# A change to a kernel

A Trainium2 kernel in raw Bass. Each change is traced through the code before it is run; then its result is given, and at the end why.

## The inputs

From the reference program:

~~~python
D_MODEL = 1024
BATCH = 1
SEQ = 256
DEPTH = 2
DEC_BATCH = 8
DEC_SEQ = 1
PAST_LEN = 2048
PAGE_SIZE = 128
N_EVEN = (DEPTH + 1) // 2
N_ODD = DEPTH // 2
SSD_HEAD_DIM = 64
SSD_HEADS = 16
D_SSD = SSD_HEADS * SSD_HEAD_DIM
SSD_GROUPS = 4
SSD_HEADS_PER_GROUP = SSD_HEADS // SSD_GROUPS
SSD_STATE = 128
SSD_CONV = 4
SSD_CHUNK = 128
SSD_CONV_DIM = D_SSD + 2 * SSD_GROUPS * SSD_STATE
DT_MIN = 0.001
DT_MAX = 0.1
GMLP_CHUNK = 128
GMLP_GROUPS = 8
D_GMLP = D_MODEL
GMLP_GROUP_DIM = D_GMLP // GMLP_GROUPS
IN_DIM = D_SSD + SSD_CONV_DIM + SSD_HEADS + 2 * D_GMLP
MIX_DIM = D_SSD + D_GMLP
D_CONF = D_MODEL
CONF_KERNEL = 31
D_FF = 2816
N_EXPERTS = 8
TOP_K = 2
RMS_EPS = 1e-6
LN_EPS = 1e-5
kernel_name = "hybrid_ssd_gmlp_conformer_moe_step"
~~~

The reference program's inputs, by name, type and shape:

~~~text
x_prompt: float32 [1, 256, 1024]
x_sample: float32 [8, 1, 1024]
state_ssm: float32 [1, 8, 16, 64, 128]
state_ssd_conv: float32 [1, 8, 3, 2048]
state_conf_conv: float32 [1, 8, 30, 1024]
norm_mix_even: float32 [1, 1024]
w_in_even: float32 [1, 1024, 5136]
ssd_conv_w: float32 [1, 4, 2048]
ssd_conv_b: float32 [1, 2048]
ssd_dt_bias: float32 [1, 16]
ssd_a_log: float32 [1, 16]
ssd_d: float32 [1, 16]
ssd_norm: float32 [1, 1024]
gmlp_ln_g: float32 [1, 1024]
gmlp_ln_b: float32 [1, 1024]
gmlp_w_s: float32 [1, 8, 128, 128]
gmlp_b_s: float32 [1, 8, 128]
w_out_even: float32 [1, 2048, 1024]
norm_ffn_even: float32 [1, 1024]
ffn_w_gate: float32 [1, 1024, 2816]
ffn_w_up: float32 [1, 1024, 2816]
ffn_w_down: float32 [1, 2816, 1024]
norm_mix_odd: float32 [1, 1024]
conf_w1: float32 [1, 1024, 2048]
conf_b1: float32 [1, 2048]
conf_dw_w: float32 [1, 31, 1024]
conf_dw_b: float32 [1, 1024]
conf_ln_g: float32 [1, 1024]
conf_ln_b: float32 [1, 1024]
conf_w2: float32 [1, 1024, 1024]
conf_b2: float32 [1, 1024]
norm_ffn_odd: float32 [1, 1024]
moe_router: float32 [1, 1024, 8]
moe_w_gate: float32 [1, 8, 1024, 2816]
moe_w_up: float32 [1, 8, 1024, 2816]
moe_w_down: float32 [1, 8, 2816, 1024]
final_norm: float32 [1024]
~~~

## The kernel

This version passes the check below. Parts that the changes do not touch are left out, as marked.

~~~python
from contextlib import ExitStack
import concourse.bass as bass
from concourse import mybir
F32 = mybir.dt.float32
I32 = mybir.dt.int32
ALU = mybir.AluOpType
ACT = mybir.ActivationFunctionType
AX = mybir.AxisListType
P = 128
D = 1024
DC = D // P
TP = 256
TS = 8
T = TP + TS
BLK = 3
ROWS = (P, P, TS)
XBC = 16
HEADS = 16
HD = 64
GR = 4
NST = 128
FF = 2816
FC = FF // P
EXP = 8
FIRST_EXPERT = 0
SEQ_RANK = (0, 4, 1, 5, 2, 3, 6, 7)
SEQ_CAP = (96, 64, 128, 64, 96, 96, 64, 64)
REPS = {64: 1, 96: 2, 128: 2}
STATIC = 7
XROUNDS = 4
SCAT = DC // 2
PIECES = 18
RING_PIECES = 10
RING_UNITS = 34
QALL = 11 * P
HTK = (0, 2, 4, 1, 3, 5)
DBLK = ((0, 3), (3, 7), (7, 11))
THIRDS = len(DBLK)
WIDE = [P * (b1 - b0) for b0, b1 in DBLK]
UP_ORDER = (0, 4, 10)
DOWN_ORDER = (8, 14, 16)
PLACES = (0, 1, 2, 3, 4, 5, 6, 8, 7, 9) + tuple(range(RING_PIECES, PIECES))
def piece_table():
    units = [0] * PIECES
    for k, (b0, b1) in enumerate(DBLK):
        for n in list(range(UP_ORDER[k], UP_ORDER[k] + 4)) + [DOWN_ORDER[k], DOWN_ORDER[k] + 1]:
            units[n] = b1 - b0
    at, starts = 0, [0] * PIECES
    for n in PLACES:
        at = 0 if n == RING_PIECES else at
        starts[n] = at
        at += units[n]
        assert at <= RING_UNITS
    before = [range(RING_PIECES, PIECES) if n < RING_PIECES else range(RING_PIECES) for n in range(PIECES)]
    last = [max(m for m in before[n] if starts[m] < starts[n] + units[n] and starts[n] < starts[m] + units[m])
            for n in range(PIECES)]
    slots = list(range(RING_PIECES))
    for n in range(RING_PIECES, PIECES):
        slots.append(min(m for m in range(RING_PIECES) if last[m] >= n and m not in slots[RING_PIECES:]))
        assert slots[n] <= last[n]
    return units, starts, last, slots
UNITS, STARTS, LAST_OVER, PIECE_SLOT = piece_table()
PIECE_OF = {}
for _k in range(THIRDS):
    for _j in range(4):
        PIECE_OF[UP_ORDER[_k] + _j] = (("gate", "up")[_j % 2], _k, _j // 2)
    for _r in range(2):
        PIECE_OF[DOWN_ORDER[_k] + _r] = ("down", _k, _r)
EARLY = (0, 8, 1, 5, 6, 2, 3, 4, 7, 9)
EARLY_WAIT = {0: ("cg", 7), 1: ("taps", 4), 5: ("taps", 6), 6: ("taps", 7), 2: ("w2", 3), 4: ("w2", 7), 7: ("ht", 5)}
SLOT_SEMS = ("w_slot0", "mw1", "w_slot1", "w_small0", "w_slot2", "w_slot3", "mw6", "w_small1", "mw8", "w_small2")
GATE_DONE = (3, 7, 13)
UP_DONE = (4, 8, 14)
KC = 31
PE_CHUNKS = (4, 5, 6, 7)
DVE_CHUNKS = (0, 1, 2, 3)
TAPS_BETWEEN = 15
MEANS_AFTER = ((), (0, 4), (1, 5), (6, 7, 2, 3))
TG = 8
CB = 32
REPL = TP + 4 * (TG - 1)
ITEMS = 1 + EXP * XROUNDS
LOADS = FF // 256
RMS_EPS = 1e-6
LN_EPS = 1e-5
NEG_BIG = -1e30
PARAMS = (("norm_mix_even", 8), ("ssd_conv_b", 16), ("ssd_norm", 8), ("gmlp_ln_g", 8), ("gmlp_ln_b", 8),
          ("norm_ffn_even", 8), ("norm_mix_odd", 8), ("conf_b1", 16), ("conf_dw_b", 8), ("conf_ln_g", 8),
          ("conf_ln_b", 8), ("conf_b2", 8), ("norm_ffn_odd", 8))
COL = {}
for _name, _n in PARAMS:
    COL[_name] = sum(n for _, n in PARAMS[:len(COL)])
PROWS = sum(n for _, n in PARAMS)
COL["ssd_conv_w"] = 128
COL["conf_dw_w"] = 256
def psum_tiles():
    out = []
    def add(name, *drained):
        out.append((name, drained))
    for i in range(6):
        add(("xT", i), ("xT_ready", i + 1))
    add("par", ("par_ready", 2))
    add("cols", ("cols_ready", 1))
    for i in range(2):
        add(("wsT", i), ("wsT_ready", i + 1))
    add("cbufT", ("cbuf_ready", 1))
    for c in range(XBC):
        add(("xbc", c), ("raw_ready", c + 1))
    add("dtp", ("dtp_ready", 1))
    for i in range(4):
        add(("crow", i), ("crow_ready", i + 1))
    add("dt", ("dt_raw", 2))
    for c in range(DC):
        add(("v", c), ("gv_ready", c + 1))
        if c == 1:
            for i in range(2):
                add(("sBC", i), ("sbc_ready", i + 1))
            add("dtT", ("dtT_ready", 1))
            add("dtrep", ("dtrep_ready", 1))
    for c in range(DC):
        add(("u", c), ("u_ready", c + 1))
    add("cs", ("cs_ready", 1))
    for i in range(4):
        add(("xtok", i), ("xdt_ready", i + 1))
    for q in range(2):
        add(("Btok", q), ("btok_ready", q + 1))
    for i in range(2):
        add(("vrow", i), ("vrow_ready", i + 1))
    for i in range(4):
        add(("vtok", i), ("vtok_ready", i + 1))
    for g in range(DC):
        add(("mx", g), ("gout_ready", 2 * g + 2))
    for i in range(2):
        add(("prevT", i), ("prevT_ready", i + 1))
    for i in range(9):
        if i < 8:
            add(("z", i), ("z_raw", i + 1))
            add(("cb", i), ("m_ready", i + 1))
            add(("cr", i), *((("seg_ready", 4 * i + 4),) + ((("ecs_ready", i - 3),) if i >= 4 else ())))
        if i >= 1:
            add(("y", i - 1), ("y_ready", 2 * i))
    for i in range(2):
        add(("fst", i), ("fst_ready", i + 1))
    for g in range(GR):
        add(("gn", g), ("gn_read", g + 1))
    for c in range(DC):
        add(("wo", c), ("res_ready", c + 1))
    for f in range(FC):
        add(("fg", f), ("fg_scaled", f + 1))
        add(("fu", f), ("fu_scaled", f + 1))
    add("wp", ("conv_prep", 1))
    for i in range(4):
        add(("cbT", i), ("ccb_ready", i + 1))
    for c in range(DC):
        add(("fd", c), ("res_ready", 8 + c + 1))
    for c in range(DC):
        add(("cv", c), ("ca_ready", c + 1))
        add(("cg", c), ("sg_ready", c + 1))
    for n, c in enumerate(PE_CHUNKS):
        add(("taps", c), ("cc_taps", n + 1))
    for i in range(2):
        add(("crw", i), ("crw_ready", i + 1))
    for c in range(DC):
        add(("w2", c), ("res_ready", 16 + c + 1))
    for i in range(3):
        add(("ht", i), ("htok_ready", i + 1))
        if i == 0:
            add("lg", ("lg_ready", 2))
    add("rtok", ("rtok_ready", 2))
    for i in range(3, 6):
        add(("ht", i), ("htok_ready", i + 1))
    add("pos", ("pos_ready", 2))
    return out
def bank_uses():
    at = [1, 1]
    out = []
    for s in range(EXP + 1):
        cap = SEQ_CAP[min(s, EXP - 1)]
        def use(*banks):
            got = tuple(at[b - 4] if b in banks else None for b in (4, 5))
            for b in banks:
                at[b - 4] += 1
            return got
        item = {"start": tuple(at)}
        item["selT"] = use(4, 5) if s and SEQ_CAP[s - 1] == 96 else use(4)
        item["T0"] = use(4) if cap == 64 else use(4, 5)
        if s:
            item["scat"] = use(4, 5)
            for _ in range(SCAT - 1):
                use(4, 5)
        item["T1"] = use(5) if cap == 64 else use(4, 5)
        item["T2"] = use(4) if cap == 64 else use(4, 5)
        item["gather"] = use(4, 5)
        out.append(item)
    return out
USES = bank_uses()
STEP4 = USES[EXP]["start"][0] - USES[EXP - 1]["start"][0]
STEP5 = USES[EXP]["start"][1] - USES[EXP - 1]["start"][1]
XMULS = THIRDS * REPS[SEQ_CAP[EXP - 1]]
MULS = [sum(THIRDS * REPS[SEQ_CAP[k]] for k in range(s)) for s in range(EXP + 1)]
MIDS = [sum(THIRDS * (SEQ_CAP[k] == 96) for k in range(s)) for s in range(EXP + 1)]
def build(nc, i, o):
    TILES = psum_tiles()
    NUM = {name: n for n, (name, _) in enumerate(TILES)}
    RING = 7
    ctx = ExitStack()
    with ctx:
        def sb(name, cols, dt=F32, parts=P):
            return ctx.enter_context(nc.sbuf_tensor(name, [parts, cols], dt))
        sems = {}
        def sem(name):
            if name not in sems:
                sems[name] = ctx.enter_context(nc.semaphore(name))
            return sems[name]
        for _, drained in TILES:
            for s, _ in drained:
                sem(s)
        both = sb("both", 32256 + 20800)
        big = both[:, 0:32256]
        ring = big[:, 0:24576]
        sBC = big[0:TS, 25600:26624]
        bstile = big[:, 26624:27648]
        XTt = big[:, 27648:29760]
        Ht = big[:, 29760:31872]
        upper = big[:, 31872:32000]
        supper = big[:, 32000:32128]
        negm = big[:, 32128:32256]
        XT = XTt[:, :].rearrange("p (c t) -> p c t", c=DC)
        H = Ht[:, :].rearrange("p (c t) -> p c t", c=DC)
# ... lines 230 to 239 left out
        def reg(at, n):
            return region[:, at:at + n]
# ... lines 242 to 248 left out
        GV = reg(8496, DC * T).rearrange("p (c t) -> p c t", c=DC)
# ... lines 250 to 267 left out
        Z = mix[:, 0:DC, :]
        U = mix[:, DC:XBC, :]
# ... lines 270 to 275 left out
        def scr(at, n):
            return ring[:, 12288 + at:12288 + at + n]
# ... lines 278 to 294 left out
        bcd = nc.dram_tensor("sample_rows", [TS, 1024], F32).ap()
        BCS = [BCr[:, :, 0:512], BCr[:, :, 512:1024], scr(0, 1024).rearrange("p (s n) -> p s n", s=2),
               big[:, 24576:25600].rearrange("p (s n) -> p s n", s=2)]
        BC_OF = (0, 1, 3, 2, 0, 1, 0, 3)
        BC_FREE = {4: 1, 5: 2, 6: 5, 7: 3}
        BC_ALL = [16 * BC_OF.count(n) for n in range(4)]
        BC_COUNT = [16 * (BC_OF[:k].count(BC_OF[k]) + 1) for k in range(TS)]
        HT = reg(0, FC * T).rearrange("p (f t) -> p f t", f=FC)
        NPE = len(PE_CHUNKS)
# ... lines 304 to 314 left out
        CC = reg(CA0 + 8240, DC * T).rearrange("p (c t) -> p c t", c=DC)
# ... lines 316 to 321 left out
        spread = [nc.dram_tensor(f"spread{n}", [P, REPL + 3], F32).ap() for n in range(NPE)]
# ... lines 323 to 338 left out
        L = rt[:, 0:24]
# ... lines 340 to 355 left out
        NT = EXP + EXP * XROUNDS + 2
# ... lines 357 to 373 left out
        LAST_BANK = ((1, 3), (0, 2), (7, 5))
# ... lines 375 to 381 left out
        hrows = nc.dram_tensor("hrows", [T, D], F32).ap()
        psum = [ctx.enter_context(nc.psum_tensor(f"ps{b}", [P, 512], F32)) for b in range(8)]
        STAT = psum[7]
        def tile(name):
            return psum[NUM[name] % RING]
        def filled(eng, name):
            eng.wait_ge(sem("psum_full"), NUM[name] + 1)
# ... lines 389 to 393 left out
        NSM = len(small_steps)
        NBIG = len(big_steps)
        LAST_TILE = [("xbc", 4 * k + 3) for k in range(4)] + [(x, 4 * k + 3) for x in "vuz" for k in range(2)]
# ... lines 397 to 400 left out
        DMAS = {"in": 1, "out": 1, "ffn": 2, "down": 1, "conf1": 2, "conf2": 1}
        STEP = {}
# ... lines 403 to 408 left out
        REP_SEMS = [(f"w_small{n}", arrived[f"w_small{n}"]) for n in range(3)] + [(f"copied{n}", BC_ALL[n]) for n in (2, 3)]
        for n in range(3):
            arrived[f"w_small{n}"] += 64
        PIECE_SEMS = [(name, arrived.get(name, 0)) for name in SLOT_SEMS]
        def piece_cols(at):
            return both[:, 1024 * STARTS[at]:1024 * (STARTS[at] + UNITS[at])]
# ... lines 415 to 418 left out
        def wview(step):
            n, slot, _, _ = STEP[step]
            return ring[:, 4096 * slot:4096 * (slot + 1)] if n < NSM else ring[:, 6144 * slot:6144 * (slot + 1)]
# ... lines 422 to 507 left out
            def weights_of(e):
                return {"gate": i["moe_w_gate"][0, e].rearrange("a (c p) n -> p (a c) n", p=P),
                        "up": i["moe_w_up"][0, e].rearrange("a (c p) n -> p (a c) n", p=P),
                        "down": i["moe_w_down"][0, e]}
            def load_piece(of, at):
                what, k, part = PIECE_OF[at]
                b0, b1 = DBLK[k]
                if what == "down":
                    dst = piece_cols(at).rearrange("p (b n) -> p b n", b=b1 - b0)
                    first = 256 * b0 + part * WIDE[k]
                    src = of[what][:, first:first + WIDE[k], :].rearrange("a (p b) n -> p (a b) n", p=P)
                else:
                    dst = piece_cols(at).rearrange("p (c n) -> p c n", c=4)
                    src = of[what][:, 4 * part:4 * part + 4, 256 * b0:256 * b0 + 2 * WIDE[k]]
                sp.dma_start(dst, src).then_inc(sem(PIECE_SEMS[PIECE_SLOT[at]][0]), 32)
# ... lines 523 to 533 left out
                    sp.wait_ge(sem("w_used"), LAST_OVER[at] + 1)
                    load_piece(of, at)
            def expert(e, seq):
                of = weights_of(bass.ds(e, 1))
                for at in range(PIECES):
                    if at >= RING_PIECES:
                        sp.wait_ge(sem("w_used"), seq * PIECES + (LAST_OVER[at] + 1))
                    else:
                        sp.wait_ge(sem("w_used"), seq * PIECES + (LAST_OVER[at] + 1 - PIECES))
                    load_piece(of, at)
            first_expert()
            sp.wait_ge(sem("ord_ready"), 1)
            def chosen(s):
                return sp.value_load(tint[0:1, s], min_val=0, max_val=EXP - 1)
# ... lines 548 to 563 left out
        def _(pool):
            g = nc.gpsimd
            order = [0]
            def then(ins):
                order[0] += 1
                ins.then_inc(sem("pool_step"), 1)
                pool.wait_ge(sem("pool_step"), order[0])
# ... lines 571 to 598 left out
            def load_state(b):
                pool.dma_start(st[:, b % 4], sdram[:, b]).then_inc(sem(f"st_loaded{b % 4}"), 16)
# ... lines 601 to 605 left out
            def decay(b):
                pool.wait_ge(sem(f"st_loaded{b % 4}"), 16 * (b // 4 + 1))
                s = st[:, b % 4]
                g.tensor_tensor(s, s, bc(drv[:, :, 8 + b], 2, [P, DC, NST]), ALU.mult).then_inc(sem("st_decayed"), 1)
# ... lines 610 to 632 left out
            for s in range(EXP):
                g.memset(seqr[:, s:s + 1], float(SEQ_RANK[s])).then_inc(sem("route_const"), 1)
                g.memset(capv[:, s:s + 1], float(SEQ_CAP[s])).then_inc(sem("route_const"), 1)
            g.iota(iota32, pattern=[[0, 4], [1, P // 4]], base=64, channel_multiplier=0,
                   allow_small_or_imprecise_dtypes=True).then_inc(sem("route_const"), 1)
# ... lines 638 to 652 left out
            def fetch_rows(s, t):
                cap = SEQ_CAP[min(s + 1, EXP - 1)]
                pool.wait_ge(sem("rows_known"), t + (s + 1))
                if s:
                    pool.wait_ge(sem("t_full5"), t * STEP5 + (USES[s - 1]["gather"][1] + 1))
                pool.sem_inc(sem("fetch_turn"), 1)
                pool.indirect_dma_start(
                    out=xrow[0:cap, :], out_offset=None, in_=hrows[:, :],
                    in_offset=bass.IndirectOffsetOnAxis(ap=rowidx[0:cap, 0:1], axis=0)).then_inc(sem("rows_loaded"), 16)
            pool.wait_ge(sem("crw_stored"), 32)
            pool.wait_ge(sem("hrows_stored"), 48)
            for s in range(STATIC):
                fetch_rows(s, 0)
            pool.wait_ge(sem("rounds_ready"), 1)
            items = pool.value_load(tint[0:1, 0:1], min_val=1, max_val=ITEMS)
            with pool.Fori(0, items) as t:
                fetch_rows(STATIC, t)
            for b in range(4):
                pool.wait_ge(sem(f"st_stored{b}"), 32)
# ... lines 672 to 676 left out
        def _(act):
# ... lines 678 to 682 left out
            def square(k, c, SQ):
                if k == 0:
                    act.wait_ge(sem("xT_ready"), 6)
                else:
                    act.wait_ge(sem("res_ready"), 8 * (k - 1) + c + 1)
                a.activation(SQ[:, c, :], (accT if k == 3 else XT)[:, c, :], ACT.Square).then_inc(sem("sq_ready"), 1)
            def load_root_table():
                a.activation(eps[:, 2:3], eps[:, 0:1], ACT.Sqrt)
            def root(name, e):
                act.wait_ge(sem("stat_full"), STATS.index(name) + 1)
                a.activation(rstd[:, :], STAT[:, 0:T], ACT.Sqrt, scale=1.0 / D, bias=eps[:, e:e + 1]).then_inc(
                    sem("stat_read"), 1)
# ... lines 695 to 736 left out
            def sample_bc(k):
                if k == 0:
                    act.wait_ge(sem("x_loaded"), 64)
                if k >= 4:
                    act.wait_ge(sem("sy_mul"), BC_FREE[k])
                act.dma_start(BCS[BC_OF[k]], bcd[k:k + 1, :].rearrange("a (s n) -> a s n", s=2).broadcast_to(
                    [P, 2, 512])).then_inc(sem(f"copied{BC_OF[k]}"), 16)
# ... lines 744 to 839 left out
            def replicate(n):
                c = PE_CHUNKS[n]
                act.wait_ge(sem("ca_ready"), c + 1)
                if n >= 2:
                    act.wait_ge(sem(REP_SEMS[n - 2][0]), REP_SEMS[n - 2][1] + 64)
                act.dma_start(spread[n], ca[:, c, 0:REPL + 3]).then_inc(sem(f"copied{n % 2}"), 16)
# ... lines 846 to 897 left out
            def moe_xg(cap, n4):
                act.wait_ge(sem("t_full4"), n4 + 1)
                a.activation(xg[:, 0:4, 0:cap], psum[4][:, 0:4 * cap].rearrange("p (c j) -> p c j", c=4),
                             ACT.Copy).then_inc(sem("t_free4"), 1)
            def moe_item(s, t):
                cap = SEQ_CAP[s]
                reps = REPS[cap]
                used = PIECES * s + t * PIECES
                def silu(k):
                    if cap == 96:
                        act.wait_ge(sem("mid_gate"), MIDS[s] + k + 1)
                    else:
                        act.wait_ge(sem("w_used"), used + GATE_DONE[k])
                    for r in range(reps):
                        n = MULS[s] + reps * k + r
                        if s == STATIC and not k:
                            act.wait_ge(sem("moe_mul"), t * XMULS + n)
                        elif n >= 2:
                            act.wait_ge(sem("moe_mul"), t * XMULS + (n - 1))
                        if cap == 96 and r:
                            act.wait_ge(sem("w_used"), used + UP_DONE[k])
                            ins = a.activation(sgm[n % 2][64:128, 0:WIDE[k]], psum[2 + k % 2][0:64, 0:WIDE[k]],
                                               ACT.Silu)
                        else:
                            ins = a.activation(sgm[n % 2][:, 0:WIDE[k]], psum[r if reps == 2 else k % 2][:, 0:WIDE[k]],
                                               ACT.Silu)
                        ins.then_inc(sem("moe_silu"), 1)
                def columns(k):
                    b0, b1 = DBLK[k]
                    n4, n5 = USES[s][f"T{k}"]
                    nb = b1 - b0
                    if n4 is not None:
                        act.wait_ge(sem("t_full4"), t * STEP4 + (n4 + 1))
                        src = psum[4][:, 0:P * nb]
                        if cap == P:
                            a.activation(hT128[:, b0:b1, 0, :], src.rearrange("p (b j) -> p b j", b=nb), ACT.Copy).then_inc(
                                sem("t_free4"), 1)
                        else:
                            a.activation(hTt[:, P * b0:P * b1], src, ACT.Copy).then_inc(sem("t_free4"), 1)
                    if n5 is not None:
                        act.wait_ge(sem("t_full5"), t * STEP5 + (n5 + 1))
                        src = psum[5][:, 0:P * nb]
                        if cap == 96:
                            a.activation(hTt[:, 1408 + 64 * b0:1408 + 64 * b1], psum[5][:, 0:64 * nb], ACT.Copy).then_inc(
                                sem("t_free5"), 1)
                        elif cap == P:
                            a.activation(hT128[:, b0:b1, 1, :], src.rearrange("p (b j) -> p b j", b=nb), ACT.Copy).then_inc(
                                sem("t_free5"), 1)
                        else:
                            a.activation(hTt[:, P * b0:P * b1], src, ACT.Copy).then_inc(sem("t_free5"), 1)
                for k in range(THIRDS):
                    silu(k)
                    columns(k)
                moe_xg(SEQ_CAP[min(s + 1, EXP - 1)], t * STEP4 + USES[s]["gather"][0])
                act.wait_ge(sem("w_used"), used + PIECES)
                n = 64 if cap == 64 else P
                a.activation(ysb[0:n, 0:512], psum[6][0:n, :], ACT.Copy).then_inc(sem("ysb_lo"), 1)
            moe_xg(SEQ_CAP[0], 0)
            act.wait_ge(sem("gate_diff"), 1)
            a.activation(gt12[:, 0:3], v12[:, 0:3], ACT.Exp).then_inc(sem("gate_exp"), 1)
            for s in range(STATIC):
                moe_item(s, 0)
            act.wait_ge(sem("rounds_ready"), 1)
            items = act.value_load(tint[0:1, 0:1], min_val=1, max_val=ITEMS)
            with act.Fori(0, items) as t:
                moe_item(STATIC, t)
            load_root_table()
            for k in range(BLK):
# ... lines 966 to 975 left out
        def _(dve):
            v = nc.vector
            order = [0]
            def then(ins):
                order[0] += 1
                ins.then_inc(sem("dve_step"), 1)
                dve.wait_ge(sem("dve_step"), order[0])
            def after(ins):
                order[0] += 1
                ins.then_inc(sem("dve_step"), 1)
            def reach():
                dve.wait_ge(sem("dve_step"), order[0])
            def col(name, c):
                return par[:, COL[name] + c:COL[name] + c + 1]
            def norm(k, gain):
                dve.wait_ge(sem("stat_read"), STATS.index(f"norm{k}") + 1)
                then(v.reciprocal(rstd[:, :], rstd[:, :]))
                for c in range(DC):
                    v.scalar_tensor_tensor(out=H[:, c, :], in0=XT[:, c, :], scalar=col(gain, c), in1=rstd[:, :],
                                           op0=ALU.mult, op1=ALU.mult).then_inc(sem("h_ready"), 1)
# ... lines 996 to 1059 left out
            def layer_norm_mean(name, src, dst_sem):
                dve.wait_ge(sem("stat_full"), STATS.index(name) + 1)
                v.tensor_scalar(muS[:, :], STAT[:, 0:T], 1.0 / D, None, ALU.mult).then_inc(sem("stat_read"), 1)
                dve.wait_ge(sem("stat_read"), STATS.index(name) + 1)
                for c in range(DC):
                    v.tensor_tensor(src[:, c, :], src[:, c, :], muS[:, :], ALU.subtract).then_inc(sem(dst_sem), 1)
            def layer_norm_rstd(name):
                dve.wait_ge(sem("stat_read"), STATS.index(name) + 1)
                then(v.reciprocal(rstd[:, :], rstd[:, :]))
# ... lines 1069 to 1080 left out
            def sample_in(k):
                dve.wait_ge(sem(f"copied{BC_OF[k]}"), BC_COUNT[k])
                v.tensor_tensor(
                    t2.rearrange("p (g r n) -> p g r n", g=GR, r=2),
                    bc(BCS[BC_OF[k]][:, 0].rearrange("p (g n) -> p g n", g=GR), 2, [P, GR, 2, NST]),
                    bc(sxd[:, :, k].rearrange("p (g r) -> p g r", r=2), 3, [P, GR, 2, NST]),
                    ALU.mult).then_inc(sem("t2_ready"), 1)
                dve.wait_ge(sem("t2_ready"), k + 1)
                dve.wait_ge(sem("st_decayed"), k + 1)
                now = st[:, k % 4]
                v.tensor_tensor(now, now, t2.rearrange("p (c n) -> p c n", c=DC), ALU.add).then_inc(sem("st_new"), 1)
            def sample_out(k):
                dve.wait_ge(sem("st_new"), k + 1)
                v.tensor_tensor(
                    t3.rearrange("p (g r n) -> p g r n", g=GR, r=2),
                    bc(BCS[BC_OF[k]][:, 1].rearrange("p (g n) -> p g n", g=GR), 2, [P, GR, 2, NST]),
                    st[:, k % 4].rearrange("p (g r) n -> p g r n", r=2), ALU.mult).then_inc(sem("sy_mul"), 1)
                dve.wait_ge(sem("sy_mul"), k + 1)
                then(v.tensor_reduce(sy[:, :, k], t3.rearrange("p (c n) -> p c n", c=DC), AX.X, ALU.add))
# ... lines 1100 to 1225 left out
            def inverse_root(k):
                dve.wait_ge(sem("stat_read"), STATS.index(f"norm{k}") + 1)
                then(v.reciprocal(rstd[:, :], rstd[:, :]))
            residual(0, "wo", gain="norm_ffn_even")
            inverse_root(1)
            def gated_up(f):
                filled(dve, ("fu", f))
                v.tensor_tensor(HT[:, f, :], tile(("fu", f))[:, 0:T], rstd[:, :], ALU.mult).then_inc(
                    sem("fu_scaled"), 1)
                dve.wait_ge(sem("fu_scaled"), f + 1)
                dve.wait_ge(sem("fg_ready"), f + 1)
                v.tensor_tensor(HT[:, f, :], HT[:, f, :], siluG[:, f % 2, :], ALU.mult).then_inc(sem("fh_ready"), 1)
# ... lines 1238 to 1274 left out
            def taps(limit):
                while limit and (chains or waiting):
                    while waiting and len(chains) < 2:
                        chains.append((waiting.pop(0), 0, 0))
                    chain = tap(chains.pop(0))
                    if chain[1] < KC:
                        chains.append(chain)
                    limit -= 1
# ... lines 1283 to 1357 left out
            def select(cap, at):
                for b in range(BLK):
                    ins = v.tensor_scalar(Sel[:, b, 0:cap], iota[:, 0:cap], at(b), None, ALU.is_equal)
                ins.then_inc(sem("sel_ready"), 1)
            select(SEQ_CAP[0], lambda b: pos0[:, b:b + 1])
            dve.wait_ge(sem("pos_ready"), 2)
            then(v.scalar_tensor_tensor(out=key, in0=cnt, scalar=8.0, in1=eidx, op0=ALU.mult, op1=ALU.subtract))
# ... lines 1365 to 1378 left out
            def moe_xg(cap, n5):
                dve.wait_ge(sem("t_full5"), n5 + 1)
                v.tensor_copy(xg[:, 4:8, 0:cap], psum[5][:, 0:4 * cap].rearrange("p (c j) -> p c j", c=4)).then_inc(
                    sem("t_free5"), 1)
            moe_xg(SEQ_CAP[0], 0)
            then(v.tensor_tensor(tmp24, L, m1, ALU.mult))
            then(v.tensor_reduce(v12[:, 3:6], k8(tmp24), AX.X, ALU.add))
# ... lines 1386 to 1395 left out
            for r in range(XROUNDS):
                after(v.tensor_scalar(nrf[:, 1 + r:2 + r], nrf[:, 0:1], float(SEQ_CAP[EXP - 1] * r), None,
                                      ALU.is_gt))
            reach()
# ... lines 1400 to 1414 left out
            for r in range(XROUNDS):
                after(v.scalar_tensor_tensor(out=ptab[:, :, EXP * (r + 1):EXP * (r + 2)], in0=k8(pm),
                                             scalar=-1000.0 - float(SEQ_CAP[EXP - 1] * r), in1=bc(capv, 1, [P, BLK, EXP]), op0=ALU.add,
                                             op1=ALU.subtract))
            reach()
            def rows_known(s, t):
                cap = SEQ_CAP[min(s + 1, EXP - 1)]
                if s:
                    dve.wait_ge(sem("rows_loaded"), t * 16 + 16 * s)
                v.tensor_copy(rowidx[0:cap, :], psum[4][0:cap, BLK * P:BLK * P + 1]).then_inc(sem("rows_known"), 1)
            def gates_turned(n4, n5=None, rows=None):
                dve.wait_ge(sem("t_full4"), n4 + 1)
                if rows:
                    rows_known(*rows)
                v.tensor_copy(SelGT[:, :], psum[4][:, 0:BLK * P]).then_inc(sem("t_free4"), 1)
                if n5 is not None:
                    dve.wait_ge(sem("t_full5"), n5 + 1)
                    v.tensor_copy(SelXT[:, :], psum[5][:, 0:BLK * P]).then_inc(sem("t_free5"), 1)
            def scattered(n4, n5):
                for b in range(SCAT):
                    lo, hi = accT[:, b, :], accT[:, SCAT + b, :]
                    dve.wait_ge(sem("t_full4"), n4 + (b + 1))
                    v.tensor_tensor(lo, lo, psum[4][:, 0:T], ALU.add).then_inc(sem("t_free4"), 1)
                    dve.wait_ge(sem("t_full5"), n5 + (b + 1))
                    v.tensor_tensor(hi, hi, psum[5][:, 0:T], ALU.add).then_inc(sem("t_free5"), 1)
            def moe_item(s, t):
                cap = SEQ_CAP[s]
                reps = REPS[cap]
                used = PIECES * s + t * PIECES
                def multiply(k):
                    b0, b1 = DBLK[k]
                    def in_blocks(of, p0=0, p1=P):
                        return of[p0:p1, 0:WIDE[k]].rearrange("p (q b) -> p b q", b=b1 - b0)
                    def act_of(r, p0=0):
                        return act_sb[p0:P, r, P * b0:P * b1].rearrange("p (b q) -> p b q", q=P)
                    if cap == 96:
                        dve.wait_ge(sem("mid_up"), MIDS[s] + k + 1)
                        n = MULS[s] + 2 * k
                        dve.wait_ge(sem("moe_silu"), n + 1)
                        v.tensor_tensor(act_of(0), in_blocks(sgm[n % 2]), in_blocks(psum[1]), ALU.mult).then_inc(
                            sem("moe_mul"), 1)
                        dve.wait_ge(sem("w_used"), used + UP_DONE[k])
                        dve.wait_ge(sem("moe_silu"), n + 2)
                        v.tensor_tensor(act_of(1, 64), in_blocks(sgm[(n + 1) % 2], 64), in_blocks(psum[2 + k % 2], 64),
                                        ALU.mult).then_inc(sem("moe_mul"), 1)
                        return
                    dve.wait_ge(sem("w_used"), used + UP_DONE[k])
                    for r in range(reps):
                        n = MULS[s] + reps * k + r
                        dve.wait_ge(sem("moe_silu"), t * XMULS + (n + 1))
                        v.tensor_tensor(act_of(r), in_blocks(sgm[n % 2]),
                                        in_blocks(psum[2 + (r if reps == 2 else k % 2)]), ALU.mult).then_inc(
                            sem("moe_mul"), 1)
                multiply(0)
                if s:
                    gates_turned(t * STEP4 + USES[s]["selT"][0], USES[s]["selT"][1], (s, t))
                else:
                    dve.wait_ge(sem("t_full4"), USES[s]["selT"][0] + 1)
                    rows_known(s, t)
                    dve.wait_ge(sem("rows_known"), 1)
                    dve.sem_inc(sem("t_free4"), 1)
                for b in range(BLK):
                    own = slice(s, s + 1) if s < STATIC else bass.ds(t + STATIC, 1)
                    ins = v.tensor_scalar(SelG[:, b, :], (iota if cap == P else iota64)[:, :], ptab[:, b, own],
                                          gtab[:, b, own], ALU.is_equal, ALU.mult)
                    if cap == 96:
                        ins = v.tensor_scalar(SelX[:, b, :], iota32, ptab[:, b, own], gtab[:, b, own],
                                              ALU.is_equal, ALU.mult)
                ins.then_inc(sem("selg_ready"), 1)
                select(SEQ_CAP[min(s + 2, EXP - 1)],
                       slot_of(slice(s + 2, s + 3) if s < STATIC else bass.ds(t + EXP + 1, 1)))
                multiply(1)
                if s:
                    scattered(t * STEP4 + USES[s]["scat"][0], t * STEP5 + USES[s]["scat"][1])
                multiply(2)
                moe_xg(SEQ_CAP[min(s + 1, EXP - 1)], t * STEP5 + USES[s]["gather"][1])
                dve.wait_ge(sem("w_used"), used + PIECES)
                if cap != 64:
                    ins = v.tensor_copy(ysb[:, 512:1024], psum[7][:, :])
                else:
                    ins = v.tensor_copy(ysb[64:128, 0:512], psum[6][64:128, :])
                ins.then_inc(sem("ysb_hi"), 1)
            def slot_of(at):
                return lambda b: ptab[:, b, at]
            dve.wait_ge(sem("crw_stored"), 32)
            dve.wait_ge(sem("t_full4"), 1)
            select(SEQ_CAP[1], slot_of(slice(1, 2)))
            for s in range(STATIC):
                moe_item(s, 0)
            items = dve.value_load(tint[0:1, 0:1], min_val=1, max_val=ITEMS)
            with dve.Fori(0, items) as t:
                moe_item(STATIC, t)
            gates_turned(items * STEP4 + (USES[EXP]["start"][0] - STEP4))
            dve.wait_ge(sem("fgain_loaded"), 16)
# ... lines 1509 to 1522 left out
        def _(pe):
            mm, tr = nc.tensor.matmul, nc.tensor.transpose
            turn = [0]
            def claim(name):
                n = turn[0]
                assert TILES[n][0] == name, (TILES[n][0], name)
                turn[0] += 1
                if n >= RING:
                    for s, value in TILES[n - RING][1]:
                        pe.wait_ge(sem(s), value)
                return psum[n % RING]
            def done(ins):
                ins.then_inc(sem("psum_full"), 1)
            def weights(step):
                _, _, name, value = STEP[step]
                pe.wait_ge(sem(name), value)
                return wview(step)
            def project(name, w, cols, nk, src, fresh=None):
                ps = claim(name)
                for c in range(nk):
                    if fresh:
                        pe.wait_ge(sem(fresh[0]), fresh[1] + c + 1)
                    ins = mm(ps[:, 0:T], w[:, c, cols:cols + P], src[:, c, :], start=c == 0, stop=c == nk - 1)
                done(ins)
            def stat(name, ready, first, SQ, c, n=DC):
                k = STATS.index(name)
                if c == 0 and k:
                    pe.wait_ge(sem("stat_read"), k)
                pe.wait_ge(sem(ready), first + c + 1)
                ins = mm(STAT[:, 0:T], ones[:, :], SQ[:, c, :], start=c == 0, stop=c == n - 1)
                if c == n - 1:
                    ins.then_inc(sem("stat_full"), 1)
            def stat_part(name, ready, SQ):
                pe.wait_ge(sem("stat_read"), STATS.index(name))
                for c in range(DC):
                    g = 32 * (c % 4)
                    pe.wait_ge(sem(ready), c + 1)
                    ins = mm(STAT[g:g + 32, 0:T], ones[:, 0:32], SQ[:, c, :], start=c < 4, stop=c >= 4)
                ins.then_inc(sem("stat_full"), 1)
            def stat_joined(name, part):
                pe.wait_ge(sem("stat_read"), STATS.index(name))
                mm(STAT[:, 0:T], ones[:, :], part, start=True, stop=True).then_inc(sem("stat_full"), 1)
            def keep_busy(n, src):
                for _ in range(n):
                    mm(STAT[:, 0:T], ident[:, :], src, start=True, stop=True)
            def stat_two(k):
                pe.wait_ge(sem("stat_read"), STATS.index(f"norm{k}"))
                pe.wait_ge(sem("sq_summed"), k)
                mm(STAT[:, 0:T], ones[:, :], SQ2[:, 0, :], start=True, stop=False)
                pe.wait_ge(sem("sq_ready"), 8 * k + DC)
                mm(STAT[:, 0:T], ones[:, :], SQ2[:, DC - 1, :], start=False, stop=True).then_inc(sem("stat_full"), 1)
# ... lines 1574 to 1750 left out
            AHEAD = 3
# ... lines 1752 to 1819 left out
            MEAN_ORDER = sum(MEANS_AFTER, ())
# ... lines 1821 to 1873 left out
            def turn_rows(name, m, k, src):
                ps = claim((name, m))
                n = ROWS[k // 2]
                for j in range(4):
                    c = 4 * (k % 2) + j
                    ins = tr(ps[0:n, P * j:P * (j + 1)], src[:, c, P * (k // 2):P * (k // 2) + n], ident[:, :])
                done(ins)
# ... lines 1881 to 1907 left out
            def gather(cap, value, n4, n5, halves=(0, 1)):
                pe.wait_ge(sem("sel_ready"), value)
                for half in halves:
                    n = (n4, n5)[half]
                    if not isinstance(n, int) or n:
                        pe.wait_ge(sem(f"t_free{4 + half}"), n)
                    for c in range(4):
                        d = 4 * half + c
                        for b in range(BLK):
                            ins = mm(psum[4 + half][:, cap * c:cap * (c + 1)], htok[:, b, P * d:P * (d + 1)],
                                     Sel[:, b, 0:cap], start=b == 0, stop=b == BLK - 1)
                    ins.then_inc(sem(f"t_full{4 + half}"), 1)
            def turn_rows_in(cap, value, n4, n5, looped):
                pe.wait_ge(sem("rows_loaded"), value)
                for half, n in enumerate((n4, n5)):
                    pe.wait_ge(sem(f"t_free{4 + half}"), n)
                    for c in range(4):
                        d = 4 * half + c
                        out, rows = psum[4 + half][:, cap * c:cap * (c + 1)], xrow[0:cap, P * d:P * (d + 1)]
                        if looped:
                            ins = mm(out, rows, ident[0:cap, 0:cap], start=True, stop=True)
                        else:
                            ins = tr(out, rows, ident[0:cap, 0:cap])
                    ins.then_inc(sem(f"t_full{4 + half}"), 1)
# ... lines 1932 to 1940 left out
                    for b in range(BLK):
                        ins = mm(psum[4][0:cap, BLK * P:BLK * P + 1], Sel[:, b, 0:cap], tokid[:, b:b + 1],
                                 start=b == 0, stop=b == BLK - 1)
                ins.then_inc(sem("t_full4"), 1)
                if n5 is not None:
                    pe.wait_ge(sem("t_free5"), n5)
                    for b in range(BLK):
                        ins = tr(psum[5][:, P * b:P * (b + 1)], SelX[:, b, :], ident[:, :])
                    ins.then_inc(sem("t_full5"), 1)
            def scatter(cap, value, selT, n4, n5, blocks):
                if 0 in blocks:
                    pe.wait_ge(sem("ysb_lo"), value)
                    pe.wait_ge(sem("ysb_hi"), value)
                    pe.wait_ge(sem("t_free4"), selT + 1)
                for b in blocks:
                    at = slice(P * b, P * b + P)
                    if cap == 96:
                        pe.wait_ge(sem("t_free4"), n4 + b)
                        pe.wait_ge(sem("t_free5"), n5 + b)
                        for m, turned in enumerate((SelGT, SelXT)):
                            for h in range(2):
                                rows = slice(64 * h, 64 * h + 64)
                                ins = mm(psum[4 + h][:, 0:T], ysb[rows, 512 * m + P * b:512 * m + P * b + P],
                                         turned[rows, 0:T], start=m == 0, stop=m == 1)
                                if m:
                                    ins.then_inc(sem(f"t_full{4 + h}"), 1)
                        continue
                    for h, n in enumerate((n4, n5)):
                        pe.wait_ge(sem(f"t_free{4 + h}"), n + b)
                        if cap == P:
                            ins = mm(psum[4 + h][:, 0:T], ysb[:, 512 * h + P * b:512 * h + P * b + P], SelGT[:, 0:T],
                                     start=True, stop=True)
                        else:
                            ins = mm(psum[4 + h][:, 0:T], ysb[64 * h:64 * h + 64, at], SelGT[64 * h:64 * h + 64, 0:T],
                                     start=True, stop=True)
                        ins.then_inc(sem(f"t_full{4 + h}"), 1)
            def sum_rows(k, h):
                n = ROWS[k]
                for j in range(4):
                    mm(psum[LAST_BANK[k][h]][0:n, P * j:P * (j + 1)], accT[:, 4 * h + j, P * k:P * k + n], ident[:, :],
                       start=j == 0, stop=False)
            def mark_sums(opened):
                for b, n in ((0, P), (1, P), (2, P), (3, P), (7, TS)):
                    mm(psum[b][0:n, 0:1], ones[0:1, 0:n], ones[0:1, 0:1], start=opened, stop=not opened)
            def moe_item(s, t):
                cap = SEQ_CAP[s]
                reps = REPS[cap]
                first = MULS[s]
                def piece(n):
                    slot = PIECE_SLOT[n]
                    loads = PIECE_SLOT.count(slot)
                    name, base = PIECE_SEMS[slot]
                    pe.wait_ge(sem(name), t * (32 * loads) + (base + 32 * (loads * s + n // RING_PIECES + 1)))
                    return piece_cols(n)
                def up(k, n, turned=None, between=None):
                    count = first + reps * k if reps == 2 else first + max(k - 1, 0)
                    for j in range(2):
                        if j and turned is not None:
                            turn_act(turned)
                        for m in range(2):
                            if count and not j:
                                pe.wait_ge(sem(("moe_silu", "moe_mul")[m]), t * XMULS + count)
                            w = piece(n + 2 * j + m).rearrange("p (c r q) -> p c r q", c=4, r=2)
                            for c in range(4):
                                for r in range(2):
                                    if cap == P:
                                        out = psum[2 * m + r][:, 0:WIDE[k]]
                                    else:
                                        out = psum[2 * m + k % 2][64 * r:64 * r + 64, 0:WIDE[k]]
                                    ins = mm(out, xg[:, 4 * j + c, 0:cap], w[:, c, r, :], start=j + c == 0,
                                             stop=j + c == 4)
                            ins.then_inc(sem("w_used"), 1)
                            if between:
                                between(2 * j + m)
                def up_mid(k, n, turned=None, between=None):
                    for j in range(2):
                        if j and turned is not None:
                            turn_act(turned)
                        ws = []
                        for m in range(2):
                            if not j and first + k:
                                pe.wait_ge(sem(("moe_silu", "moe_mul")[m]), first + max(2 * k - 1, 0))
                            w = piece(n + 2 * j + m).rearrange("p (c r q) -> p c r q", c=4, r=2)
                            ws.append(w)
                            for c in range(4):
                                for r in range(2):
                                    ins = mm(psum[m][64 * r:64 * r + 64, 0:WIDE[k]], xg[:, 4 * j + c, 0:64], w[:, c, r, :],
                                             start=j + c == 0, stop=j + c == 4)
                            if j:
                                ins.then_inc(sem(("mid_gate", "mid_up")[m]), 1)
                            if between and j + m == 0:
                                between(0)
                        if not j and first + k:
                            pe.wait_ge(sem("moe_mul"), first + max(2 * k - 2, 0))
                        for c in range(4):
                            for m in range(2):
                                for r in range(2):
                                    at = 64 * m + 32 * r
                                    ins = mm(psum[2 + k % 2][at:at + 32, 0:WIDE[k]], xg[:, 4 * j + c, 64:96],
                                             ws[m][:, c, r, :], start=j + c == 0, stop=j + c == 4)
                        ins.then_inc(sem("w_used"), 2)
                def turn_act(k):
                    b0, b1 = DBLK[k]
                    pe.wait_ge(sem("moe_mul"), t * XMULS + (first + reps * (k + 1)))
                    for bank, at, step in ((4, USES[s][f"T{k}"][0], STEP4), (5, USES[s][f"T{k}"][1], STEP5)):
                        if at is None:
                            continue
                        pe.wait_ge(sem(f"t_free{bank}"), t * step + at)
                        for b in range(b0, b1):
                            if cap == 96 and bank == 5:
                                ins = tr(psum[5][:, 64 * (b - b0):64 * (b - b0 + 1)],
                                         act_sb[64:128, 1, P * b:P * (b + 1)], ident[64:128, 64:128])
                                continue
                            ins = tr(psum[bank][:, P * (b - b0):P * (b - b0 + 1)],
                                     act_sb[:, bank - 4 if cap == P else 0, P * b:P * (b + 1)], ident[:, :])
                        ins.then_inc(sem(f"t_full{bank}"), 1)
                def down(k, n, between=None):
                    b0, b1 = DBLK[k]
                    for bank, at, step in ((4, USES[s][f"T{k}"][0], STEP4), (5, USES[s][f"T{k}"][1], STEP5)):
                        if at is not None:
                            pe.wait_ge(sem(f"t_free{bank}"), t * step + (at + 1))
                    if k == 0 and s:
                        pe.wait_ge(sem("ysb_lo"), t + s)
                        pe.wait_ge(sem("ysb_hi"), t + s)
                    ws = []
                    for r in range(2):
                        w = piece(n + r).rearrange("p (b n) -> p b n", b=b1 - b0)
                        ws.append(w)
                        for b in range(b0, b1):
                            for h in range(2):
                                if cap == P:
                                    out, lhsT = psum[6 + h][:, :], hT128[:, b, r, :]
                                else:
                                    out, lhsT = psum[6][64 * h:64 * h + 64, :], hT64[:, b, r, :]
                                ins = mm(out, lhsT, w[:, b - b0, 512 * h:512 * (h + 1)], start=b + r == 0,
                                         stop=b + r == 11)
                        if cap != 96:
                            ins.then_inc(sem("w_used"), 1)
                        if between:
                            between(r + 1)
                    if cap == 96:
                        for b in range(b0, b1):
                            for h in range(2):
                                for r in range(2):
                                    at = 64 * h + 32 * r
                                    ins = mm(psum[7][at:at + 32, :], hT32[:, b, r, :],
                                             ws[r][:, b - b0, 512 * h:512 * (h + 1)], start=b == 0, stop=b == 10)
                        ins.then_inc(sem("w_used"), 2)
                if cap == 96:
                    up = up_mid
                pe.wait_ge(sem("t_free4"), t * STEP4 + ((USES[s - 1]["gather"][0] if s else 0) + 1))
                pe.wait_ge(sem("t_free5"), t * STEP5 + ((USES[s - 1]["gather"][1] if s else 0) + 1))
                if s == STATIC:
                    mark_sums(False)
                up(0, 0)
                turn_gates(t + s, t * STEP4 + USES[s]["selT"][0], USES[s]["selT"][1],
                           (SEQ_CAP[min(s + 1, EXP - 1)], s, t + (s + 2)))
                up(1, 4, 0)
                def scatter_block(b):
                    scatter(SEQ_CAP[s - 1], t + s, t * STEP4 + USES[s]["selT"][0], t * STEP4 + USES[s]["scat"][0],
                            t * STEP5 + USES[s]["scat"][1], (b,))
                if s:
                    scatter_block(0)
                down(0, 8, scatter_block if s else None)
                def between_up(i):
                    if i == 0 and s:
                        scatter_block(3)
                    if s == STATIC and i == 1:
                        pe.wait_ge(sem("moe_mul"), t * XMULS + (first + 2 * reps))
                        pe.wait_ge(sem("t_free4"), t * STEP4 + (USES[s]["scat"][0] + SCAT))
                        pe.wait_ge(sem("t_free5"), t * STEP5 + (USES[s]["scat"][1] + SCAT))
                    if s == STATIC and i:
                        sum_rows(*((0, 0), (0, 1), (2, 0))[i - 1])
                def between_down(r):
                    if r == 1:
                        turn_act(2)
                    if s == STATIC:
                        sum_rows(1, r - 1)
                up(2, 10, 1, between_up)
                down(1, 14, between_down)
                turn_rows_in(SEQ_CAP[min(s + 1, EXP - 1)], t * 16 + 16 * (s + 1), t * STEP4 + USES[s]["gather"][0],
                             t * STEP5 + USES[s]["gather"][1], s >= STATIC)
                down(2, 16)
            def drained(banks):
                for n in range(len(TILES) - RING, len(TILES)):
                    if n % RING in banks:
                        for s, value in TILES[n][1]:
                            pe.wait_ge(sem(s), value)
            pe.wait_ge(sem("htok_ready"), 6)
            drained((5,))
            gather(SEQ_CAP[0], 1, 0, 0, (1,))
            drained((4,))
            gather(SEQ_CAP[0], 1, 0, 0, (0,))
            drained((0, 1, 2, 3, 6))
            for s in range(STATIC):
                moe_item(s, 0)
            pe.wait_ge(sem("rounds_ready"), 1)
            items = pe.value_load(tint[0:1, 0:1], min_val=1, max_val=ITEMS)
            pe.wait_ge(sem("moe_silu"), MULS[STATIC])
            pe.wait_ge(sem("moe_mul"), MULS[STATIC])
            mark_sums(True)
            with pe.Fori(0, items) as t:
                moe_item(STATIC, t)
            after = items * STEP4 + (USES[EXP]["start"][0] - STEP4)
            turn_gates(items + STATIC, after)
            pe.wait_ge(sem("t_free5"), items * STEP5 + (USES[EXP]["start"][1] - STEP5))
            sum_rows(2, 1)
            pe.wait_ge(sem("ysb_lo"), items + STATIC)
            pe.wait_ge(sem("ysb_hi"), items + STATIC)
            pe.wait_ge(sem("t_free4"), after + 1)
            for k in range(BLK):
                n = ROWS[k]
                for h in range(2):
                    mm(psum[LAST_BANK[k][h]][0:n, :], SelGT[64 * h:64 * h + 64, P * k:P * k + n],
                       ysb[64 * h:64 * h + 64, 0:512], start=False, stop=True).then_inc(sem("psum_full"), 1)
STATS = ("norm0", "lnv_mean_part", "lnv_mean", "lnv_var_part", "lnv_var", "norm1", "norm2", "lnc_mean", "lnc_var", "norm3")
_INS = ['x_prompt', 'x_sample', 'state_ssm', 'state_ssd_conv', 'state_conf_conv', 'norm_mix_even', 'w_in_even',
        'ssd_conv_w', 'ssd_conv_b', 'ssd_dt_bias', 'ssd_a_log', 'ssd_d', 'ssd_norm', 'gmlp_ln_g', 'gmlp_ln_b',
        'gmlp_w_s', 'gmlp_b_s', 'w_out_even', 'norm_ffn_even', 'ffn_w_gate', 'ffn_w_up', 'ffn_w_down',
        'norm_mix_odd', 'conf_w1', 'conf_b1', 'conf_dw_w', 'conf_dw_b', 'conf_ln_g', 'conf_ln_b', 'conf_w2',
        'conf_b2', 'norm_ffn_odd', 'moe_router', 'moe_w_gate', 'moe_w_up', 'moe_w_down', 'final_norm']
_OUTS = [("y_prompt", (1, TP, D)), ("y_sample", (TS, 1, D)), ("ssm_prompt", (1, 1, HEADS, HD, NST)),
         ("ssd_conv_prompt", (1, 1, 3, XBC * P)), ("conf_conv_prompt", (1, 1, KC - 1, D)),
         ("ssm_sample", (1, TS, HEADS, HD, NST)), ("ssd_conv_sample", (1, TS, 3, XBC * P)),
         ("conf_conv_sample", (1, TS, KC - 1, D)), ("gmlp_v", (1, TS, 1, D))]
def kernel(**inputs):
    import numpy as _np
    import concourse.bacc as _bacc
    from concourse import mybir as _mybir
    from concourse.bass_utils import run_bass_kernel_spmd as _run
    nc = _bacc.Bacc("TRN2", target_bir_lowering=False, num_devices=1, dynamic_dma_scratch_size=8192)
    arrays, ins, outs = {}, {}, {}
    for name in _INS:
        a = _np.ascontiguousarray(inputs[name])
        arrays[f"in_{name}_dram"] = a
        ins[name] = nc.dram_tensor(f"in_{name}_dram", a.shape, _mybir.dt.from_np(a.dtype), kind="ExternalInput").ap()
    for name, shape in _OUTS:
        outs[name] = nc.dram_tensor(f"out_{name}_dram", shape, _mybir.dt.float32, kind="ExternalOutput").ap()
    build(nc, ins, outs)
    r = _run(nc, [arrays], core_ids=[0])
    return tuple(r.results[0][f"out_{name}_dram"] for name, _ in _OUTS)
~~~

## The check

Each version is built for the chip and then run in the instruction-level simulator with its race detector on. The run must end, and the outputs must be finite and agree with the reference within bounds. A version can fail by a data race, a semaphore race, a deadlock, NaN or inf, wrong values, a read of memory that it has not written, or a refusal by the build. The simulator fills memory that was never written with NaN and refuses most reads of bytes that still belong to an earlier tile. The race detector takes semaphore waits and drains, with what follows from them, as order. Queue order serves between TensorE's matmuls and transposes, except in the row-tile case below; on another engine it does not order a compute instruction's write after an earlier compute instruction's read, whatever the distance. It also counts as data races, when nothing orders them, two engines on one PSUM bank and 32-partition quadrant, reads included; two matmuls from different row tiles of one tiling mode into one bank and quadrant; and two Pool instructions in which different Q7 cores both read or both write the same 16 partitions, the cores being counted from each operand's start partition. A wait on an engine's compute instruction covers its earlier compute instructions. Most reads of SBUF or PSUM bytes last written under another tensor's name are refused, padding included.

## Change 1, to the kernel above

~~~diff
--- before.py
+++ after.py
@@ -23,8 +23,8 @@
 FC = FF // P
 EXP = 8
 FIRST_EXPERT = 0
-SEQ_RANK = (0, 4, 1, 5, 2, 3, 6, 7)
-SEQ_CAP = (96, 64, 128, 64, 96, 96, 64, 64)
+SEQ_RANK = (0, 4, 2, 5, 1, 6, 3, 7)
+SEQ_CAP = (96, 64, 96, 64, 128, 64, 96, 64)
 REPS = {64: 1, 96: 2, 128: 2}
 STATIC = 7
 XROUNDS = 4
~~~

### Trace

1. The diff is one hunk with two lines.
   - `SEQ_RANK` goes from (0,4,1,5,2,3,6,7) to (0,4,2,5,1,6,3,7). It is written by Pool into `seqr`.
   - `SEQ_CAP` goes from (96,64,128,64,96,96,64,64) to (96,64,96,64,128,64,96,64). It drives `capv`, `USES`, `STEP4`, `STEP5`, `MULS`, `MIDS`, `REPS`, the banks 0–3, 6 and 7 each item uses, and `ysb`, `SelX`, `Sel`, `xg`, `xrow` and `hTt`.

2. Does each rank keep its capacity? Old pairs: rank 0→96, 4→64, 1→128, 5→64, 2→96, 3→96, 6→64, 7→64. New pairs: 0→96, 4→64, 2→96, 5→64, 1→128, 6→64, 3→96, 7→64. The mapping is identical, so routing capacity is unchanged.

3. Counts. Muls per item are 6,3,6,3,6,3,6, so `MULS` = 0,6,9,15,18,24,27,33; `MULS[7]` was 33 before too. `XMULS` stays 3. `MIDS` is 0 at s=0, 3 at s=2 and 6 at s=6, agreeing with PE's three `mid_gate` increments per 96 item.

4. Do the static transitions hold? The pairs are 96→64, 64→96, 96→64, 64→128, 128→64, 64→96.
   - At s=2, `up_mid` waits `moe_silu`/`moe_mul` ≥ 9, all earlier multiplies, before writing banks 0 and 1. Its mixed bank waits `moe_mul` ≥ 9.
   - At s=4, `up` waits 18; at s=5, 24.
   - Bank 7, written by `down` at s=0, 2, 4, is next written two items later. In between, `down(0, 8, ...)` of item s+1 waits `ysb_hi` ≥ s+1.
   - `SelX` from item 0 is turned in item 1, and DVE passes `t_full5` there before rewriting it in item 2.
   
   These close on those waits.

5. Bank 5 for item 7: `use(4, 5) if s and SEQ_CAP[s - 1] == 96` now gives `selT` both banks at s=7, because `SEQ_CAP[6]` is 96. `STEP5` counts that extra use, and DVE's `gates_turned` copies `SelXT` each trip. The body of `turn_gates` is partly left out; its printed tail has the matching `t_full5`. No count mismatch appears in the printed lines.

6. Entering the loop. Item 6 is now cap 96. Its last `down(2, 16)` writes `psum[7][at:at + 32, :]` in all four quadrants, then `ins.then_inc(sem("w_used"), 2)`. DVE's item 6 ends with `dve.wait_ge(sem("w_used"), used + PIECES)` and, since `cap != 64`, `v.tensor_copy(ysb[:, 512:1024], psum[7][:, :])`, which raises `ysb_hi` to 7.

   On PE, what follows `moe_item(6, 0)`? `rounds_ready` ≥ 1, a load of `items`, `moe_silu` ≥ 33, `moe_mul` ≥ 33, then `mark_sums(True)`. That last call does `mm(psum[b][0:n, 0:1], ..., start=opened, ...)` for b = 7, n = 8: a write to column 0 of partitions 0–7 of bank 7.

7. Does any of those waits cover DVE's copy? The 33rd multiply is item 6's `multiply(2)`, which precedes DVE's `moe_xg` and then the copy. The 33rd silu also comes before, on ACT. `rounds_ready` is set by left-out lines, but it is a one-time signal of the round count. The DVE stream loads the same `items` only after its static items, yet ACT and Pool also wait on that signal, and nothing printed ties it to `ysb_hi`. A value that followed DVE's item 6 copy would be needed to order this; the printed DVE code between item 6 and the loop raises nothing of the kind.

   PE's next `ysb_hi` wait is in item 7's `scatter`/`down`, after `mark_sums(True)`. PE's own `w_used` releases DVE and PE carries on at once, so the two accesses meet. The Trainium skill says that TensorE writing and VectorE reading one bank and quadrant must be semaphore-guarded, or `PSUM_COLLISION` follows.

8. Was this pair absent before? With `SEQ_CAP[6]` = 64 DVE copied `psum[6][64:128, :]`, and item 5's bank 7 read was closed by `ysb_hi` ≥ 6 in item 6's `down`. So the exposure is new.

9. Repeated trips: inside the loop, `scatter_block` passes `SEQ_CAP[s - 1]` = 96 for every t. At t=0 `ysb` is item 6's 96 layout. At t ≥ 1 it holds item 7's 64 layout (`ysb[64:128, 0:512]`), so columns 512–1023 and `SelXT` are stale. If `items` exceeds 1 the sums are wrong; the routing counts cannot be formed here.

10. Weighing: the bank 7 write against DVE's read is unordered on every schedule and is met on leaving item 6, before any second trip. The wrong scatter depends on the data and comes later. No deadlock or build refusal follows from the printed lines. The forecast is a data race on PSUM bank 7.

Verdict before the run: it fails with a data race (chance of passing: 3 in 100).

### Result

The version failed with a data race.

~~~text
PsumBankConflict: PSUM bank conflict (core 0): DVE READ(ps7) and the earlier PE WRITE(ps7) both use PSUM bank 7, partitions 0-31, and nothing orders them: the earlier instruction is PE instruction #3467 and engine DVE is only synchronized with PE instructions through #3457.
Prior Instruction I-7681 :  PE Matmult out=[dt.float32@ps7_set:[[512, 8], [1, 1]]] in=[dt.float32@ones_set:[[128, 1], [1, 1]], dt.float32@ones_set:[[128, 1], [1, 8]]] start_tensor_calc=False stop_tensor_calc=True tile_size=(32, 32) tile_position=(0, 0) 
Current Instruction I-3147 : DVE TensorCopy wait:S[w_used]>=126 out=[dt.float32@both_set+44544:[[53056, 128], [1, 512]]] in=[dt.float32@ps7_set:[[512, 128], [1, 512]]]  update:S[ysb_hi]++1
~~~

## Trying a fix

Steps 6 to 9 found it: the 8-row PE write is mark_sums(True), the DVE read at w_used>=126 (7 × 18) is item 6's. Since the loop also fixes SEQ_CAP[6]'s layout for every trip, a wait alone leaves step 9's fault; position 6 must be 64.

~~~diff
--- before.py
+++ after.py
@@ -24,6 +24,6 @@
 EXP = 8
 FIRST_EXPERT = 0
-SEQ_RANK = (0, 4, 2, 5, 1, 6, 3, 7)
-SEQ_CAP = (96, 64, 96, 64, 128, 64, 96, 64)
+SEQ_RANK = (0, 4, 2, 5, 1, 3, 6, 7)
+SEQ_CAP = (96, 64, 96, 64, 128, 96, 64, 64)
 REPS = {64: 1, 96: 2, 128: 2}
 STATIC = 7
~~~

Swapping positions 5 and 6 keeps the rest of the new order and every rank's capacity. Item 6 no longer reads bank 7, and items 6 and 7 share one layout on every trip. MULS[5] = 24, MULS[6] = 30 and MIDS[5] = 6 equal the original's. The new risk is the step from 128 to 96: its waits at 24 cover banks 0 to 3 and ysb_hi covers bank 7. Left-out code remains a small risk. Chance of passing: 90 in 100.

The patched version passed the check.

The pass confirms that the race is gone, with 128 before 96; whether `items` exceeded 1 is not shown, nor was the patched version run on a chip. The patch cures both faults but gives up part of the change: positions 5 and 6 return to ranks 3 and 6.

"is mark_sums(True)" is false: `start_tensor_calc=False` marks `mark_sums(False)`. "must be 64" is false: the race can also be closed by a wait for `ysb_hi` ≥ 7 on PE before `mark_sums(True)`. The layout fault can be closed by letting DVE clear `SelX` in item 7 once PE has turned it, so that `SelXT` is zero from the second trip on.

## Why change 1 failed

The deciding rule is the Trainium skill's on PSUM: two engines on one bank and 32-partition quadrant need a semaphore between them, whichever columns they touch. Both `mark_sums` calls before item 7's first matmuls break it alike. Before the change, item 6 had capacity 64 and its copies read bank 6, which `mark_sums` does not write.

The second fault has its own rule: the loop body is built once, so its `scatter` takes `SEQ_CAP[6]` on every trip. From the second trip on it must also fit what item 7 left. A first half in the 96 layout reads `ysb` as the 64 layout does; the second half adds stale columns 512–1023 wherever `SelXT` is not zero.

A chip is exposed to the race too: the skill says an overlap raises `PSUM_COLLISION` and spoils the read, and a write that lands first replaces values not yet copied.

The trace in hindsight. The forecast was right. Steps 6 and 7 decided it. They named `mark_sums(True)`; the message's flags show the twin `mark_sums(False)`, which the same missing wait leaves open.

Step 9 is false in "If `items` exceeds 1 the sums are wrong": `iota32` starts at 64, so stale `SelXT` is nonzero only where item 6's expert has more than 64 rows. Under that condition the fault is real. The patched version removes it, since items 6 and 7 both have capacity 64; no run shown tells whether it was ever met.

Step 5 leaned on the partly left-out `turn_gates`, and step 7 on the unprinted setter of `rounds_ready`; the message settles that it gives no order.

To carry over. When a reordering of items changes which PSUM bank the last item before a loop drains, check that whatever TensorE writes to that bank, in the quadrants drained, on entering the loop is ordered after the drain, for example by a wait on it or on a later compute instruction of the same engine, not merely on earlier multiplies. Check too that a loop body built for its predecessor's layout fits its own on the next trip.
